# First feed-forward stage: weight low-part splitting for the streamed units divided between the vector and gpsimd engines

A Trainium2 kernel in raw Bass, reviewed for correctness before it was run.

## The reference

~~~python
import math, functools
import jax, jax.numpy as jnp
from jax import lax
import numpy as np
D_MODEL = 1024
BATCH = 1
SEQ = 1024
DEPTH = 1
DEC_BATCH = 8
DEC_SEQ = 1
PAST_LEN = 8192
PAGE_SIZE = 128
MIX_WIDTH = D_MODEL
SB_WIDTH = MIX_WIDTH // 2
SSM_WIDTH = MIX_WIDTH - SB_WIDTH
SB_HEAD_DIM = 64
SB_HEADS = SB_WIDTH // SB_HEAD_DIM
SB_BIAS_INIT = -8.0
SSM_GROUP = 16
SSM_GROUPS = SSM_WIDTH // SSM_GROUP
SSM_STATE = 64
D_FF = 2816
N_MEM = 256
X_HEADS = 4
X_HEAD_DIM = D_MODEL // X_HEADS
Q_BLOCK = 128
EPS = 1e-6
DT_MIN = 0.001
DT_MAX = 0.1
A_RE_CLIP = -1e-4
kernel_name = 'hymba_stickbreak_s5_macaron_step'
F32 = jnp.float32
def rmsnorm(x, g):
    xf = x.astype(F32)
    y = xf * lax.rsqrt(jnp.mean(xf * xf, axis=-1, keepdims=True) + EPS)
    return (y * g.astype(F32)).astype(x.dtype)
def half_ffn(x, g, w_gate, w_up, w_down):
    h = rmsnorm(x, g)
    return x + 0.5 * ((jax.nn.silu(h @ w_gate) * (h @ w_up)) @ w_down)
def sb_weights(z, q_pos, k_pos):
    mask = k_pos[None, :] < q_pos[:, None]
    log_keep = jnp.where(mask, jax.nn.log_sigmoid(-z), 0.0)
    after = lax.cumsum(log_keep, axis=z.ndim - 1, reverse=True) - log_keep
    return jnp.where(mask, jnp.exp(jax.nn.log_sigmoid(z) + after), 0.0)
def sb_prompt(q, k, v, bias):
    b, l, h, d = q.shape
    nb = l // Q_BLOCK
    scale = d ** -0.5
    k_pos = jnp.arange(l)
    bias_f = bias.astype(F32)[None, :, None, None]
    qb = q.reshape(b, nb, Q_BLOCK, h, d).transpose(1, 0, 2, 3, 4)
    qpos = jnp.arange(l).reshape(nb, Q_BLOCK)
    def block(args):
        q_blk, q_p = args
        z = jnp.einsum('bqhd,bkhd->bhqk', q_blk, k).astype(F32) * scale + bias_f
        w = sb_weights(z, q_p, k_pos)
        return jnp.einsum('bhqk,bkhd->bqhd', w.astype(v.dtype), v)
    o = lax.map(block, (qb, qpos))
    return o.transpose(1, 0, 2, 3, 4).reshape(b, l, h * d)
def sb_sample(q, k_new, v_new, bias, k_past, v_past):
    b, l, h, d = q.shape
    past = k_past.shape[1]
    scale = d ** -0.5
    q_pos = past + jnp.arange(l)
    k_pos = jnp.arange(past + l)
    bias_f = bias.astype(F32)[None, :, None, None]
    z = jnp.concatenate([jnp.einsum('bqhd,bkhd->bhqk', q, k_past),
                         jnp.einsum('bqhd,bkhd->bhqk', q, k_new)], axis=-1).astype(F32) * scale + bias_f
    w = sb_weights(z, q_pos, k_pos).astype(v_new.dtype)
    o = (jnp.einsum('bhqk,bkhd->bqhd', w[..., :past], v_past)
         + jnp.einsum('bhqk,bkhd->bqhd', w[..., past:], v_new))
    return o.reshape(b, l, h * d)
def s5_discretize(a_re, a_im, log_dt, b_re, b_im):
    dt = jnp.exp(log_dt.astype(F32))[:, None]
    lam_re = jnp.minimum(a_re.astype(F32), A_RE_CLIP)
    lam_im = a_im.astype(F32)
    mag = jnp.exp(lam_re * dt)
    ab_re = mag * jnp.cos(lam_im * dt)
    ab_im = mag * jnp.sin(lam_im * dt)
    den = lam_re * lam_re + lam_im * lam_im
    nr = ab_re - 1.0
    f_re = (nr * lam_re + ab_im * lam_im) / den
    f_im = (ab_im * lam_re - nr * lam_im) / den
    br = b_re.astype(F32)
    bi = b_im.astype(F32)
    bb_re = f_re[..., None] * br - f_im[..., None] * bi
    bb_im = f_re[..., None] * bi + f_im[..., None] * br
    return ab_re, ab_im, bb_re, bb_im
def _complex_affine_combine(e1, e2):
    a1r, a1i, b1r, b1i = e1
    a2r, a2i, b2r, b2i = e2
    return (a2r * a1r - a2i * a1i, a2r * a1i + a2i * a1r,
            a2r * b1r - a2i * b1i + b2r, a2r * b1i + a2i * b1r + b2i)
def s5_mix(u, s0_re, s0_im, a_re, a_im, log_dt, b_re, b_im, c_re, c_im, d_skip, w_glu, b_glu):
    bsz, l, _ = u.shape
    uf = u.astype(F32)
    ug = uf.reshape(bsz, l, SSM_GROUPS, SSM_GROUP)
    ab_re, ab_im, bb_re, bb_im = s5_discretize(a_re, a_im, log_dt, b_re, b_im)
    bu_re = jnp.einsum('blgc,gpc->blgp', ug, bb_re)
    bu_im = jnp.einsum('blgc,gpc->blgp', ug, bb_im)
    a_r = jnp.broadcast_to(ab_re, bu_re.shape)
    a_i = jnp.broadcast_to(ab_im, bu_im.shape)
    p_re, p_im, s_re, s_im = lax.associative_scan(
        _complex_affine_combine, (a_r, a_i, bu_re, bu_im), axis=1)
    if s0_re is not None:
        s0r = s0_re.astype(F32)[:, None]
        s0i = s0_im.astype(F32)[:, None]
        s_re, s_im = (s_re + p_re * s0r - p_im * s0i,
                      s_im + p_re * s0i + p_im * s0r)
    y = (jnp.einsum('blgp,gcp->blgc', s_re, c_re.astype(F32))
         - jnp.einsum('blgp,gcp->blgc', s_im, c_im.astype(F32)))
    y = y.reshape(bsz, l, SSM_WIDTH) + d_skip.astype(F32) * uf
    g = jax.nn.gelu(y)
    out = g * jax.nn.sigmoid(g @ w_glu.astype(F32) + b_glu.astype(F32))
    return out.astype(u.dtype), s_re[:, -1], s_im[:, -1]
def memory_kv(mem, g_mem, w_xk, w_xv):
    b, m, _ = mem.shape
    hm = rmsnorm(mem, g_mem)
    return ((hm @ w_xk).reshape(b, m, X_HEADS, X_HEAD_DIM),
            (hm @ w_xv).reshape(b, m, X_HEADS, X_HEAD_DIM))
def cross_attend(h, w_xq, w_xo, mem_k, mem_v):
    b, l, _ = h.shape
    q = (h @ w_xq).reshape(b, l, X_HEADS, X_HEAD_DIM)
    s = jnp.einsum('blhd,bmhd->bhlm', q, mem_k).astype(F32) * (X_HEAD_DIM ** -0.5)
    p = jax.nn.softmax(s, axis=-1).astype(mem_v.dtype)
    o = jnp.einsum('bhlm,bmhd->blhd', p, mem_v).reshape(b, l, D_MODEL)
    return o @ w_xo
def layer_step(x, lp, sb_fn, s0_re, s0_im, mem_k, mem_v):
    b, l, _ = x.shape
    x = half_ffn(x, lp['g_ffn1'], lp['w_ffn1_gate'], lp['w_ffn1_up'], lp['w_ffn1_down'])
    h = rmsnorm(x, lp['g_mix'])
    proj = h @ lp['w_in']
    q, k, v, u = jnp.split(proj, [SB_WIDTH, 2 * SB_WIDTH, 3 * SB_WIDTH], axis=-1)
    q = q.reshape(b, l, SB_HEADS, SB_HEAD_DIM)
    k = k.reshape(b, l, SB_HEADS, SB_HEAD_DIM)
    v = v.reshape(b, l, SB_HEADS, SB_HEAD_DIM)
    o_sb = sb_fn(q, k, v, lp['sb_bias'])
    o_ssm, s_re, s_im = s5_mix(u, s0_re, s0_im, lp['ssm_a_re'], lp['ssm_a_im'], lp['ssm_log_dt'],
                               lp['ssm_b_re'], lp['ssm_b_im'], lp['ssm_c_re'], lp['ssm_c_im'],
                               lp['ssm_d'], lp['w_glu'], lp['b_glu'])
    mixed = jnp.concatenate([rmsnorm(o_sb, lp['g_sb_out']), rmsnorm(o_ssm, lp['g_ssm_out'])], axis=-1)
    x = x + mixed @ lp['w_out']
    x = x + cross_attend(rmsnorm(x, lp['g_xattn']), lp['w_xq'], lp['w_xo'], mem_k, mem_v)
    x = half_ffn(x, lp['g_ffn2'], lp['w_ffn2_gate'], lp['w_ffn2_up'], lp['w_ffn2_down'])
    return x, k, v, s_re, s_im
def setup_inputs(seed: int = 0) -> dict:
    key = jax.random.key(seed)
    ks = iter(jax.random.split(key, 48))
    def nrm(shape, scale):
        return jax.random.normal(next(ks), shape, F32) * scale
    def gain(shape):
        return 1.0 + 0.02 * jax.random.normal(next(ks), shape, F32)
    L = DEPTH
    n_pages = PAST_LEN // PAGE_SIZE
    n_used = DEC_BATCH * n_pages
    n_pool = n_used + max(1, n_used // 4)
    dm = D_MODEL ** -0.5
    inp = {}
    inp['x_prompt'] = nrm((BATCH, SEQ, D_MODEL), 1.0)
    inp['x_sample'] = nrm((DEC_BATCH, DEC_SEQ, D_MODEL), 1.0)
    inp['cache_k'] = nrm((L, n_pool, PAGE_SIZE, SB_HEADS, SB_HEAD_DIM), 1.0)
    inp['cache_v'] = nrm((L, n_pool, PAGE_SIZE, SB_HEADS, SB_HEAD_DIM), 1.0)
    inp['state_ssm_re'] = nrm((L, DEC_BATCH, SSM_GROUPS, SSM_STATE), 0.5)
    inp['state_ssm_im'] = nrm((L, DEC_BATCH, SSM_GROUPS, SSM_STATE), 0.5)
    inp['cache_mem_k'] = nrm((L, DEC_BATCH, N_MEM, X_HEADS, X_HEAD_DIM), 1.0)
    inp['cache_mem_v'] = nrm((L, DEC_BATCH, N_MEM, X_HEADS, X_HEAD_DIM), 1.0)
    inp['page_table'] = jax.random.permutation(next(ks), n_pool)[:n_used].reshape(
        DEC_BATCH, n_pages).astype(jnp.int32)
    inp['mem_prompt'] = nrm((BATCH, N_MEM, D_MODEL), 1.0)
    inp['g_ffn1'] = gain((L, D_MODEL))
    inp['w_ffn1_gate'] = nrm((L, D_MODEL, D_FF), dm)
    inp['w_ffn1_up'] = nrm((L, D_MODEL, D_FF), dm)
    inp['w_ffn1_down'] = nrm((L, D_FF, D_MODEL), D_FF ** -0.5)
    inp['g_mix'] = gain((L, D_MODEL))
    inp['w_in'] = nrm((L, D_MODEL, 3 * SB_WIDTH + SSM_WIDTH), dm)
    inp['sb_bias'] = SB_BIAS_INIT + nrm((L, SB_HEADS), 0.1)
    inp['ssm_a_re'] = -0.5 + nrm((L, SSM_GROUPS, SSM_STATE), 0.01)
    inp['ssm_a_im'] = (jnp.pi * jnp.arange(SSM_STATE, dtype=F32))[None, None, :] + nrm(
        (L, SSM_GROUPS, SSM_STATE), 0.01)
    inp['ssm_log_dt'] = jax.random.uniform(next(ks), (L, SSM_GROUPS), F32,
                                           math.log(DT_MIN), math.log(DT_MAX))
    inp['ssm_b_re'] = nrm((L, SSM_GROUPS, SSM_STATE, SSM_GROUP), (2 * SSM_GROUP) ** -0.5)
    inp['ssm_b_im'] = nrm((L, SSM_GROUPS, SSM_STATE, SSM_GROUP), (2 * SSM_GROUP) ** -0.5)
    inp['ssm_c_re'] = nrm((L, SSM_GROUPS, SSM_GROUP, SSM_STATE), (2 * SSM_STATE) ** -0.5)
    inp['ssm_c_im'] = nrm((L, SSM_GROUPS, SSM_GROUP, SSM_STATE), (2 * SSM_STATE) ** -0.5)
    inp['ssm_d'] = nrm((L, SSM_WIDTH), 1.0)
    inp['w_glu'] = nrm((L, SSM_WIDTH, SSM_WIDTH), SSM_WIDTH ** -0.5)
    inp['b_glu'] = nrm((L, SSM_WIDTH), 0.01)
    inp['g_sb_out'] = gain((L, SB_WIDTH))
    inp['g_ssm_out'] = gain((L, SSM_WIDTH))
    inp['w_out'] = nrm((L, MIX_WIDTH, D_MODEL), MIX_WIDTH ** -0.5)
    inp['g_xattn'] = gain((L, D_MODEL))
    inp['g_mem'] = gain((L, D_MODEL))
    inp['w_xq'] = nrm((L, D_MODEL, D_MODEL), dm)
    inp['w_xk'] = nrm((L, D_MODEL, D_MODEL), dm)
    inp['w_xv'] = nrm((L, D_MODEL, D_MODEL), dm)
    inp['w_xo'] = nrm((L, D_MODEL, D_MODEL), dm)
    inp['g_ffn2'] = gain((L, D_MODEL))
    inp['w_ffn2_gate'] = nrm((L, D_MODEL, D_FF), dm)
    inp['w_ffn2_up'] = nrm((L, D_MODEL, D_FF), dm)
    inp['w_ffn2_down'] = nrm((L, D_FF, D_MODEL), D_FF ** -0.5)
    inp['g_final'] = gain((D_MODEL,))
    return inp
def reference(x_prompt, x_sample, cache_k, cache_v, state_ssm_re, state_ssm_im,
              cache_mem_k, cache_mem_v, page_table, mem_prompt,
              g_ffn1, w_ffn1_gate, w_ffn1_up, w_ffn1_down, g_mix, w_in, sb_bias,
              ssm_a_re, ssm_a_im, ssm_log_dt, ssm_b_re, ssm_b_im, ssm_c_re, ssm_c_im,
              ssm_d, w_glu, b_glu, g_sb_out, g_ssm_out, w_out,
              g_xattn, g_mem, w_xq, w_xk, w_xv, w_xo,
              g_ffn2, w_ffn2_gate, w_ffn2_up, w_ffn2_down, g_final):
    dec_b = page_table.shape[0]
    yp, ys = x_prompt, x_sample
    kp_l, vp_l, ks_l, vs_l = [], [], [], []
    srp_l, sip_l, srs_l, sis_l = [], [], [], []
    mkp_l, mvp_l = [], []
    for l in range(DEPTH):
        lp = dict(g_ffn1=g_ffn1[l], w_ffn1_gate=w_ffn1_gate[l], w_ffn1_up=w_ffn1_up[l],
                  w_ffn1_down=w_ffn1_down[l], g_mix=g_mix[l], w_in=w_in[l], sb_bias=sb_bias[l],
                  ssm_a_re=ssm_a_re[l], ssm_a_im=ssm_a_im[l], ssm_log_dt=ssm_log_dt[l],
                  ssm_b_re=ssm_b_re[l], ssm_b_im=ssm_b_im[l], ssm_c_re=ssm_c_re[l],
                  ssm_c_im=ssm_c_im[l], ssm_d=ssm_d[l], w_glu=w_glu[l], b_glu=b_glu[l],
                  g_sb_out=g_sb_out[l], g_ssm_out=g_ssm_out[l], w_out=w_out[l],
                  g_xattn=g_xattn[l], w_xq=w_xq[l], w_xo=w_xo[l],
                  g_ffn2=g_ffn2[l], w_ffn2_gate=w_ffn2_gate[l], w_ffn2_up=w_ffn2_up[l],
                  w_ffn2_down=w_ffn2_down[l])
        mk_p, mv_p = memory_kv(mem_prompt, g_mem[l], w_xk[l], w_xv[l])
        yp, kp, vp, srp, sip = layer_step(yp, lp, sb_prompt, None, None, mk_p, mv_p)
        k_past = cache_k[l][page_table].reshape(dec_b, -1, SB_HEADS, SB_HEAD_DIM)
        v_past = cache_v[l][page_table].reshape(dec_b, -1, SB_HEADS, SB_HEAD_DIM)
        sb_fn = functools.partial(sb_sample, k_past=k_past, v_past=v_past)
        ys, ksm, vsm, srs, sis = layer_step(ys, lp, sb_fn, state_ssm_re[l], state_ssm_im[l],
                                            cache_mem_k[l], cache_mem_v[l])
        kp_l.append(kp); vp_l.append(vp); ks_l.append(ksm); vs_l.append(vsm)
        srp_l.append(srp); sip_l.append(sip); srs_l.append(srs); sis_l.append(sis)
        mkp_l.append(mk_p); mvp_l.append(mv_p)
    y_prompt = rmsnorm(yp, g_final)
    y_sample = rmsnorm(ys, g_final)
    return (y_prompt, y_sample,
            jnp.stack(kp_l), jnp.stack(vp_l), jnp.stack(ks_l), jnp.stack(vs_l),
            jnp.stack(srp_l), jnp.stack(sip_l), jnp.stack(srs_l), jnp.stack(sis_l),
            jnp.stack(mkp_l), jnp.stack(mvp_l))
_drawn_inputs = setup_inputs
def setup_inputs(seed=0):
    import zlib
    import numpy as np
    out = dict(_drawn_inputs(seed))
    spreads = {}
    factors = {'g_ffn1': 5.635,
     'g_mix': 2.701,
     'ssm_a_re': 58.089,
     'b_glu': 37.161,
     'g_sb_out': 96.24,
     'g_ssm_out': 84.588,
     'g_xattn': 44.762,
     'g_mem': 8.319,
     'g_ffn2': 24.536}
    for name, (base, spread) in spreads.items():
        noise = np.random.default_rng([zlib.crc32(name.encode()), seed]).standard_normal(out[name].shape)
        drawn = base * np.exp(spread * noise) if base else spread * noise
        out[name] = __import__('jax').numpy.asarray(drawn.astype(out[name].dtype))
    for name, factor in factors.items():
        out[name] = (out[name] * factor).astype(out[name].dtype)
    return out
~~~

## The kernel before

This version passed the check below.

Parts that the change does not touch are left out, as marked.

~~~python
import math
from contextlib import ExitStack
import concourse.bass as bass
from concourse import mybir
from concourse.alu_op_type import AluOpType as ALU
F32 = mybir.dt.float32
F32R = mybir.dt.float32r
I32 = mybir.dt.int32
ACT = mybir.ActivationFunctionType
AX = mybir.AxisListType
ds = bass.ds
P = 128
EPS = 1e-6
KD = 8
NP = 1024
NS = 8
NT = NP + NS
D = 1024
FF = 2816
RAW_RING = 2
W_RING = 3
PROMPT_TILES = [(0, 512), (512, 512)]
ALL_TILES = [(0, 344), (344, 344), (688, 344)]
PI2_MID = 0.0019350051879882812
PI2_LOW = 2 * math.pi - 6.28125 - PI2_MID
PI_BELOW = 3.1415925
class Stream:
# ... lines 28 to 54 left out
    def hi(self, act, n, c, turn, free=None, used=None):
# ... lines 56 to 63 left out
        act.activation(self.k.whi[(c + self.first) % W_RING][:, 0:self.width], self.slots[s][:, 0:self.width], ACT.Copy).then_inc(self.hi_done, 1)
    def lo(self, dve, n, c):
        dve.wait_ge(self.hi_done, n + 1)
        if isinstance(n, int) and n < self.split_ahead:
# ... lines 68 to 90 left out
class Late:
    def __init__(self, k, name, tiles, src, gain, hi, lo, square=None, acc=None, root=None, mean=None, banks=(), blocks=KD,
                 first=1):
        self.k, self.tiles, self.src, self.gain, self.blocks, self.first_sums = k, tiles, src, gain, blocks, first
        self.has_root = root is not None
        self.hi_, self.lo_, self.square_, self.acc, self.root, self.mean_, self.banks = hi, lo, square, acc, root, mean, banks
        self.hi_done, self.lo_done, self.squared, self.added, self.summed, self.averaged, self.rooted, self.inverse = (
            k.sem(f"{name}_{s}") for s in ("hi_done", "lo_done", "squared", "added", "summed", "averaged", "rooted", "inverse"))
# ... lines 99 to 103 left out
    def hi(self, act, m):
        t, k, t0, n = self.at(m)
        act.activation(self.hi_[:, k, t0:t0 + n], self.src(k, t0, n), ACT.Copy, scale=self.gain(k)).then_inc(self.hi_done, 1)
    def lo(self, v, m):
        t, k, t0, n = self.at(m)
        v.wait_ge(self.hi_done, m + 1)
# ... lines 110 to 158 left out
class Final:
    GROUPS = [(0, 2, P), (2, 3, P), (5, 3, P), (8, 1, NS)]
    TILES_BEFORE = (1, 2, 3, 3)
    GROUP_OF = (0, 0, 1, 1, 1, 2, 2, 2, 3)
    BANKS = 5
    SUM_BANK = (5, 5, 5, 6)
# ... lines 165 to 274 left out
class Project:
    def __init__(self, k, name, count, src, hi, lo, tiles, banks, blocks=KD, late=None, more=(), operand=None, prepared=False):
        self.prepared = prepared
        self.k, self.count, self.src, self.hi_, self.lo_, self.late, self.operand = k, count, src, hi, lo, late, operand
        self.tiles, self.banks, self.blocks = tiles, banks, blocks
        self.w = Stream(k, name, blocks * P, more)
# ... lines 281 to 297 left out
    def act(self, act, drain=None, ahead=True, beside=None):
        T = len(self.tiles)
# ... lines 300 to 331 left out
    def dve_ahead(self, v):
        if not self.late or self.prepared:
            for n in range(3):
                self.w.lo(v, n, n)
            return
        self.w.lo(v, 0, 0)
        later = {self.late.count() - 4: 1, self.late.count() - 1: 2}
        for m in range(self.late.count()):
            self.late.lo(v, m)
            if m in later:
                self.w.lo(v, later[m], later[m])
        if self.late.has_root:
            for t in range(len(self.tiles)):
                self.late.adds(v, t)
    def dve(self, v, drain=None, ahead=True, beside=None):
        T = len(self.tiles)
        def step(n, c, turn):
# ... lines 349 to 354 left out
            if not isinstance(n, int) or n + 3 < self.count:
                self.w.lo(v, n + 3, (c + 3) % 6)
            if beside:
                beside(n)
# ... lines 359 to 361 left out
    def pe(self, pe, beside=None):
        T = len(self.tiles)
# ... lines 364 to 384 left out
class Timetable:
    PER_GROUP = 12
    TICKS = 132
    FROM = (0, 18, 36, 54, 72, 90, 108, 124)
    AFTER = 24
    CHUNKS = 32
    QUADS = 16
    SCORED_HERE = 7
    WEIGHED_HERE = 6
    KEEP, SOFT, SUMS, LATER, TRI, LOGW, WEIGH, VALUES = range(1, 9)
    OWN = COLUMNS = VALUES + QUADS
    STORE = OWN + 1
    ROOM = (26, 22, 19, 29, 26, 29, 19, 29, 12, 19, 19, 19)
# ... lines 398 to 418 left out
class Decode:
    PAGES = 64
    KC = 2
    KR = 4
    VR = 8
# ... lines 424 to 599 left out
class LastKeys:
    SAMPLE = NS - 1
    PAGES = 64
    CHUNKS = 32
    KC = 2
    KR = 4
    FIRST_UNIT, UNITS = 3, 12
# ... lines 607 to 644 left out
class LastWeights:
    PAGES = 64
    BANK = 7
# ... lines 648 to 702 left out
class Values:
    VR = 16
    FIRST = Timetable.WEIGHED_HERE
    COUNT = NS - FIRST
    BANKS = (6, 7)
# ... lines 708 to 715 left out
    FIRST_PAGES = range(VR)
    OTHERS = range(VR, COUNT * 64)
# ... lines 718 to 763 left out
class Kernel:
    SPLIT_AHEAD = {"ffn": 2, "m": 2, "xo": 1}
    FIRST_SLOT = {"m": 1}
# ... lines 767 to 771 left out
    def sem(self, name):
        return self.nc.alloc_semaphore(name=name)
# ... lines 774 to 780 left out
    def persistent(self):
# ... lines 782 to 794 left out
        self.psum = self.ctx.enter_context(nc.psum_tensor("banks", [P, 8 * 512], F32))
# ... lines 796 to 798 left out
        scratch = lambda name, shape: nc.dram_tensor(name, shape, F32).ap()
# ... lines 800 to 805 left out
        self.qs_dram = nc.dram_tensor("qs_scratch", [NS, 512], F32).ap()
        self.xq_dram = nc.dram_tensor("xq_scratch", [NS, D], F32).ap()
        self.us_dram = nc.dram_tensor("us_scratch", [NS, 512], F32).ap()
# ... lines 809 to 840 left out
    def samples_ahead(self):
        nc, a, o, ps, place = self.nc, self.a, self.o, self.ps, self.place
        CH, RING, NFF, FB = 256, 5, FF // 256, FF // P
        T, L, C, G = 16, 8, 16, 32
        SAMPLES = KD * NS
# ... lines 846 to 894 left out
        TURNED, SUMS = small(1)[:, 0:SAMPLES], small(0)[:, 0:NS]
        GAINS_PS, ROW_SUM = ps[3][:, 0:60], ps[6][0:NS, 0:1]
        BANKS_IN = (3, 4, 2, 7)
        KERNELS = lambda c: {8: range(0, 3), 9: range(3, 6), 10: range(6, 8)}.get(c, ())
        TURNS = lambda n: range(4 * n, 4 * n + 4) if n < 2 else ()
# ... lines 900 to 921 left out
        GAINS = ["g_ffn1", "g_mix", "g_xattn", "g_mem", "g_ffn2", "g_final"]
# ... lines 923 to 1359 left out
                            for m in range(4):
                                t_ = i_ // 2 * 4 + m
                                i = mm(b[32 * m:32 * m + C, 0:P], bb[j][r, t_], ck[j][r, t_, 0:L].rearrange("p k c -> p (k c)"),
                                       start=j == 0, stop=j == 1)
                        i.then_inc(q["turned"], 1)
                pre(NFF - 1)
                for n in range(NFF):
                    pe.wait_ge(landed[(DOWN0 + n) % RING], 16 * ((DOWN0 + n) // RING + 1))
                    pe.wait_ge(q["g"], 1)
                    for f in (2 * n, 2 * n + 1):
                        r = 32 * (f % 4)
                        for half_ in range(2):
                            i = mm(ps[3 + half_][r:r + 32, :], gT[:, f], wide_view(DOWN0 + n)[:, f % 2, half_ * 512:(half_ + 1) * 512],
                                   start=f < 4, stop=f >= FB - 4)
                    i.then_inc(q["used"], 1)
                    for i_ in TURNS(n):
                        if i_ == 0:
                            pe.wait_ge(q["v"], self.ssm_gt)
                        b = begin(("g", i_))
                        for m in range(4):
                            i = pe.transpose(b[:, m * P:(m + 1) * P], gt[i_ // 4][:, 4 * (i_ % 4) + m].rearrange("p l c -> p (l c)"), self.ident[:, :])
                        i.then_inc(q["turned"], 1)
                    if n == 6:
                        pe.wait_ge(q["p_inverse"], 5)
                        for tb in range(8):
                            i = mm(ps[tb // 4][:, tb % 4 * P:(tb % 4 + 1) * P], inv[:, tb:tb + 1].to_broadcast([P, P]), self.ident[:, :],
                                   start=True, stop=True)
                            if tb % 4 == 3:
                                i.then_inc(q["p_spread"], 1)
                pe.wait_ge(q["acc_sb"], NFF + 2)
                for k in range(KD):
                    i = mm(TURNED[:, k * NS:(k + 1) * NS], ac[:, 2 + k // 4, k % 4 * P:(k % 4 + 1) * P], sel[:, :], start=True, stop=True)
                i.then_inc(q["delta"], 1)
                pe.wait_ge(q["inverse"], 4)
                def out_rows(b):
                    pe.wait_ge(q["moved"], b + 1)
                    if b == 0:
                        pe.wait_ge(q["taken"], len(order))
                    elif b == 1:
                        pe.wait_ge(q["rooted"], 3)
                    else:
                        pe.wait_ge(q["rows_sb"], b - 1)
                    mm(ps[5 + b % 2][0:NS, :], sel[:, :], ac[:, b], start=True, stop=True).then_inc(q["rows_ps"], 1)
                def first_gate_tile(t):
                    if t == 0:
                        pe.wait_ge(self.lo_ahead["ffn"], 1)
                    pe.wait_ge(q["p_lo"], (t + 1) * KD)
                    for k in range(KD):
                        i = three_passes(pe, ps[t], self.whi[0][:, k * P:(k + 1) * P], self.wlo[0][:, k * P:(k + 1) * P],
                                         self.hhi[:, k, t * 512:(t + 1) * 512], self.hlo[:, k, t * 512:(t + 1) * 512], k == 0, k == KD - 1)
                    i.then_inc(self.ffn_gate_ps, 1)
                for c in range(8):
                    n = IN0 + c
                    pe.wait_ge(landed[n % RING], 16 * (n // RING + 1))
                    for k in range(KD):
                        r = 32 * (k % 4)
                        i = mm(ps[BANKS_IN[c // 2]][r:r + 32, c % 2 * CH:(c % 2 + 1) * CH], hT[:, 1, k], wide_view(n)[:, k], start=k < 4, stop=k >= 4)
                    i.then_inc(q["used"], 1)
                    if c == 1:
                        sums_by_row()
                    if c % 2 and c > 1:
                        out_rows(c // 2 - 1)
                    if c == 4:
                        first_gate_tile(0)
                out_rows(3)
                first_gate_tile(1)
    def ffn1(self):
        nc, a, ps = self.nc, self.a, self.ps
        self.cursor = self.arena
        name, tiles, gate, up, down = "ffn", PROMPT_TILES, a["w_ffn1_gate"], a["w_ffn1_up"], a["w_ffn1_down"]
        T, N, GROUPS, DOWNS, DR = 2, NP, FF // 256, 2 * KD, 2
        plan = Timetable()
        hhi, hlo = self.hhi, self.hlo
        self.cursor += 2 * 4 * KD * N
        ghi = self.at(f"{name}_ghi", [P, 2, N], F32R)
        glo = self.at(f"{name}_glo", [P, 2, N], F32R)
        sg = self.at(f"{name}_silu", [P, T, 512])
        gt = self.at(f"{name}_g", [P, T, 512])
        GATE, UP = (0, 1), (2, 3)
        DOWN = (4, 5, 2, 3, 0, 1, 4, 5, 2, 3, 0, 1, 2, 3, 4, 5)
        last_down = lambda bank: max(m for m in range(DOWNS) if DOWN[m] == bank)
        d = Decode(self, name)
        w = Stream(self, name)
        gate_ps = self.ffn_gate_ps
        up_ps = self.sem(f"{name}_up_ps")
        silu = self.sem(f"{name}_silu")
        g_done = self.sem(f"{name}_g_done")
        g_hi = self.sem(f"{name}_g_hi")
        g_lo = self.sem(f"{name}_g_lo")
        down_ps = self.sem(f"{name}_down_ps")
        drained = self.sem(f"{name}_drained")
        units = [("gate", 0, 0)]
        for i in range(GROUPS):
            units += [("up", i, 0), ("gate", i, 1), ("up", i, 1)]
            if i < GROUPS - 1:
                units += [("gate", i + 1, 0)]
            units += [("down", i, 0), ("down", i, 1)]
        number = {u: n for n, u in enumerate(units)}
        def weight_unit(n):
            kind, i, f = units[n]
            if kind == "down":
                return down.rearrange("(b p) n -> p b n", p=P)[:, i * 2 + f:i * 2 + f + 1, :], 1
            return (gate if kind == "gate" else up).rearrange("(k p) n -> p k n", p=P)[:, :, (i * 2 + f) * P:(i * 2 + f + 1) * P], 8
        def split_in(t):
            i, at = divmod(t, plan.PER_GROUP)
            n = {0: 2, 1: 3, 2: 4, 4: 5, 6: 6, 8: 7}.get(at)
            return [] if n is None or i * 6 + n >= len(units) else [i * 6 + n]
        def freed(n):
            kind, i, f = units[n - 3]
            if kind == "down":
                return down_ps, i * DOWNS + DOWNS + 1
            return (gate_ps if kind == "gate" else up_ps), i * (2 * T) + (f + 1) * T
        ticks = range(plan.TICKS)
        with nc.Block() as block:
            @block.sync
            def _(sp):
                def load(n):
                    if n < len(units):
                        src, parts = weight_unit(n)
                        w.load(sp, n, n % 6, src, parts)
                load(0)
                load(1)
                sp.wait_ge(self.rows_out, 64)
                d.load_tables(sp)
                load(2)
                load(3)
                for n in range(d.KR):
                    d.load_k(sp, n)
                for t in ticks:
                    for n in split_in(t):
                        load(n + RAW_RING)
                    for n in plan.chunks(t):
                        if n + d.KR < plan.SCORED_HERE * plan.CHUNKS:
                            d.load_k(sp, n + d.KR)
                w.next_stage(sp, len(units), "in")
            @block.gpsimd
            def _(pool):
                d.prepare(pool)
                begun = 0
                for t in ticks:
                    until = min(4 * plan.quads_before(t) + d.VR, plan.WEIGHED_HERE * d.PAGES)
                    for n in range(begun, until if t >= plan.FROM[1] + 2 else 0):
                        d.load_v(pool, n)
                        begun = n + 1
            @block.scalar
            def _(act):
                act.sem_inc(silu, T)
                w.hi(act, 0, 0, 1)
                w.hi(act, 1, 1, 1)
                def hi(n):
                    w.hi(act, n, n % 6, n // 2 + 1, *(freed(n) if n >= 3 else (None, None)))
                def silu_tile(i, f, t):
                    act.wait_ge(gate_ps, i * (2 * T) + (f * T + t + 1))
                    act.wait_ge(g_done, i * (2 * T) + (f * T + t + 1))
                    act.activation(sg[:, t], ps[GATE[t]], ACT.Silu).then_inc(silu, 1)
                def g_hi_tile(i, f, t):
                    act.wait_ge(g_done, i * (2 * T) + (f * T + t + 1 + T))
                    act.wait_ge(down_ps, i * DOWNS + 1)
                    act.activation(ghi[:, f, t * 512:(t + 1) * 512], gt[:, t], ACT.Copy).then_inc(g_hi, 1)
                def beside(t):
                    if (b := plan.sample(t, plan.KEEP)) is not None:
                        d.log_keep(act, b)
                    if (b := plan.sample(t, plan.WEIGH)) is not None:
                        d.weights(act, b)
                silu_tile(0, 0, 0)
                silu_tile(0, 0, 1)
                for t in ticks:
                    i, at = divmod(t, plan.PER_GROUP)
                    if (b := plan.weighed(t, plan.STORE)) is not None:
                        d.store(act, b)
                    if at in (2, 3):
                        g_hi_tile(i, 0, at - 2)
                    elif at in (6, 7):
                        g_hi_tile(i, 1, at - 6)
                    for n in split_in(t):
                        hi(n)
                    if at in (3, 4):
                        silu_tile(i, 1, at - 3)
                    elif at in (7, 8) and i + 1 < GROUPS:
                        silu_tile(i + 1, 0, at - 7)
                    beside(t)
                for t in range(plan.TICKS, plan.TICKS + plan.AFTER):
                    if (b := plan.weighed(t, plan.STORE)) is not None:
                        d.store(act, b)
                    beside(t)
                act.wait_ge(self.weights_kept, 16 * (plan.SCORED_HERE - plan.WEIGHED_HERE))
            @block.vector
            def _(v):
                w.credits_dve(v)
                v.sem_inc(g_done, T)
                v.sem_inc(g_lo, T)
                w.lo(v, 0, 0)
                w.lo(v, 1, 1)
                def g_tile(i, f, t):
                    v.wait_ge(up_ps, i * (2 * T) + (f * T + t + 1))
                    v.wait_ge(silu, i * (2 * T) + (f * T + t + 1 + T))
                    v.wait_ge(g_lo, i * (2 * T) + (f * T + t + 1))
                    v.tensor_tensor(gt[:, t], sg[:, t], ps[UP[t]], ALU.mult).then_inc(g_done, 1)
                def g_lo_tile(i, f, t):
                    v.wait_ge(g_hi, i * (2 * T) + (f * T + t + 1))
                    part = slice(t * 512, (t + 1) * 512)
                    v.tensor_tensor(glo[:, f, part], gt[:, t], ghi[:, f, part].bitcast(F32), ALU.subtract).then_inc(g_lo, 1)
                def beside(t):
                    if (b := plan.sample(t, plan.SOFT)) is not None:
                        d.softplus(v, b)
                    if (b := plan.sample(t, plan.LATER)) is not None:
                        d.later_pages(v, b)
                    if (b := plan.sample(t, plan.LOGW)) is not None:
                        d.log_weights(v, b)
                    if (b := plan.weighed(t, plan.OWN)) is not None:
                        d.own_heads(v, b)
                def drain(i, m):
                    tile, k = divmod(m, KD)
                    x = self.xT[:, k, tile * 512:(tile + 1) * 512]
                    v.wait_ge(down_ps, i * DOWNS + (m + 2))
                    v.scalar_tensor_tensor(out=x, in0=ps[DOWN[m]], scalar=0.5, in1=x, op0=ALU.mult,
                                           op1=ALU.add).then_inc(drained, 1)
                for t in ticks:
                    i, at = divmod(t, plan.PER_GROUP)
                    chunks = iter(plan.chunks(t))
                    tiles_down = iter(range(4 * (at - 8), 4 * (at - 7)) if at >= 8 else ())
                    def drain_next():
                        m = next(tiles_down, None)
                        if m is not None:
                            drain(i, m)
                    def score_next():
                        n = next(chunks, None)
                        if n is not None:
                            d.score(v, n)
                            drain_next()
                            d.score_heads(v, n)
                            drain_next()
                    if at in (1, 2):
                        g_tile(i, 0, at - 1)
                    elif at in (5, 6):
                        g_tile(i, 1, at - 5)
                    for n in split_in(t):
                        w.lo(v, n, n % 6)
                    beside(t)
                    score_next()
                    if at in (2, 3):
                        g_lo_tile(i, 0, at - 2)
                    elif at in (6, 7):
                        g_lo_tile(i, 1, at - 6)
                    score_next()
                    score_next()
                    for m in tiles_down:
                        drain(i, m)
                    if (b := plan.sample(t, 0)) is not None:
                        d.add_bias(v, b)
                for t in range(plan.TICKS, plan.TICKS + plan.AFTER):
                    beside(t)
            @block.tensor
            def _(pe):
                pe.sem_inc(down_ps, 1)
                def unit_tile(kind, i, f, t):
                    is_up = kind == "up"
                    n = number[kind, i, f]
                    if t == 0:
                        w.ready(pe, n)
                    pe.wait_ge(g_done if is_up else silu, i * (2 * T) + (f * T + t + 1))
                    bank = (UP if is_up else GATE)[t]
                    if is_up and f == 0 and i:
                        pe.wait_ge(drained, (i - 1) * DOWNS + last_down(bank) + 1)
                    elif not is_up and f == 1 and i:
                        pe.wait_ge(drained, (i - 1) * DOWNS + last_down(bank) + 1)
                    for k in range(KD):
                        last = three_passes(pe, ps[bank], self.whi[n % 3][:, k * P:(k + 1) * P],
                                            self.wlo[n % 3][:, k * P:(k + 1) * P], hhi[:, k, t * 512:(t + 1) * 512],
                                            hlo[:, k, t * 512:(t + 1) * 512], k == 0, k == KD - 1)
                    last.then_inc(up_ps if is_up else gate_ps, 1)
                def down_tile(i, m):
                    t, k = divmod(m, KD)
                    n0 = number["down", i, 0]
                    if m == 0:
                        w.ready(pe, n0)
                        w.ready(pe, n0 + 1)
                    if k == 0:
                        pe.wait_ge(g_lo, i * (2 * T) + (2 * T + t + 1))
                    before = [x for x in range(m) if DOWN[x] == DOWN[m]]
                    if before:
                        pe.wait_ge(drained, i * DOWNS + before[-1] + 1)
                    elif DOWN[m] in GATE:
                        units_of_gate = min(2 * i + 3, 2 * GROUPS)
                        pe.wait_ge(silu, units_of_gate * T + DOWN[m] - GATE[0] + 1)
                    elif DOWN[m] in UP:
                        pe.wait_ge(g_done, i * (2 * T) + (T + DOWN[m] - UP[0] + 1 + T))
                    elif i:
                        pe.wait_ge(drained, (i - 1) * DOWNS + last_down(DOWN[m]) + 1)
                    for f in range(2):
                        j = three_passes(pe, ps[DOWN[m]], self.whi[(n0 + f) % 3][:, k * P:(k + 1) * P],
                                         self.wlo[(n0 + f) % 3][:, k * P:(k + 1) * P], ghi[:, f, t * 512:(t + 1) * 512],
                                         glo[:, f, t * 512:(t + 1) * 512], f == 0, f == 1)
                    j.then_inc(down_ps, 1)
                def beside(t):
                    for n in plan.quads(t):
                        d.weigh(pe, n)
                    if (b := plan.weighed(t, plan.COLUMNS)) is not None:
                        d.columns(pe, b)
                    if (b := plan.sample(t, plan.SUMS)) is not None:
                        d.page_sums(pe, b)
                    if (b := plan.sample(t, plan.TRI)) is not None:
                        d.within_page(pe, b)
                for t in ticks:
                    i, at = divmod(t, plan.PER_GROUP)
                    if at < 6:
                        unit_tile(("up", "gate", "up")[at // 2], i, (0, 1, 1)[at // 2], at % 2)
                    elif at < 8:
                        if i + 1 < GROUPS:
                            unit_tile("gate", i + 1, 0, at - 6)
                    else:
                        for m in range(4 * (at - 8), 4 * (at - 7)):
                            down_tile(i, m)
                    beside(t)
                for t in range(plan.TICKS, plan.TICKS + plan.AFTER):
                    beside(t)
    def seven_operands(self, name):
        H, KH = NT // 2, KD // 2
        block = KH * H * 4 / 1024
        where = {"b11": (4, 5), "t2": (6, 7), "t3": (0, 1), "t4": (2, 12), "b21": (3, 8), "t1": (9, 13), "b22": (10, 11)}
        hi = [self.place(f"{name}_{x}_hi", [P, KH, H], block * h, F32R) for x, (h, _) in where.items()]
        lo = [self.place(f"{name}_{x}_lo", [P, KH, H], block * l, F32R) for x, (_, l) in where.items()]
        sums = {x: self.place(f"{name}_{x}", [P, KH, H], block * (16 if x == "t3" else l)) for x, (_, l) in where.items()}
        return hi, lo, [sums[x] for x in where], self.place(f"{name}_acc", [P, 3, 344], 14 * block)
    def seven_ahead(self, proj, gain):
        tiles = ALL_TILES
        H, KH = NT // 2, KD // 2
        B11, T2, T3, T4, _, T1, _ = range(7)
        hi, lo, total, acc = self.seven = self.seven_operands("ffn2")
        b12 = self.place("xo_next_b12", [P, KH, H], 15 * KH * H * 4 / 1024)
        square = self.place("xo_next_square", [P, 3, 344], 14 * KH * H * 4 / 1024 + 4.03125)
        b11_hi, b11_lo, b12_in, t1_sum, t2_sum, t2_hi, t2_lo, t3_sum, t4_sum, squared, added = (self.sem(f"xo_next_{n}") for n in (
            "b11_hi", "b11_lo", "b12_in", "t1_sum", "t2_sum", "t2_hi", "t2_lo", "t3_sum", "t4_sum", "squared", "added"))
        x = self.xT
        g = lambda k: self.gains[:, gain, k:k + 1]
        def act(eng):
            def beside(n):
                for t, (t0, size) in enumerate(tiles):
                    eng.wait_ge(proj.drained, len(proj.banks) + 3 * n + t + 1)
                    j = 3 * (n - 1) + t
                    if j >= 3:
                        eng.wait_ge(added, j - 2)
                    eng.activation(square[:, j % 3, 0:size] if n else acc[:, t, 0:size], x[:, n, t0:t0 + size], ACT.Square).then_inc(squared, 1)
                k = n % KH
                if n < KH:
                    eng.activation(hi[B11][:, k], x[:, k, 0:H], ACT.Copy, scale=g(k)).then_inc(b11_hi, 1)
                    eng.activation(b12[:, k], x[:, k, H:NT], ACT.Copy, scale=g(k)).then_inc(b12_in, 1)
                else:
                    eng.wait_ge(t2_sum, k + 1)
                    eng.activation(hi[T2][:, k], total[T2][:, k], ACT.Copy).then_inc(t2_hi, 1)
            return beside
        def dve(v):
            def beside(n):
                k = n % KH
                if n >= KH:
                    v.wait_ge(proj.drained, len(proj.banks) + 3 * n + 3)
                    v.scalar_tensor_tensor(out=total[T2][:, k], in0=x[:, n, H:NT], scalar=g(n), in1=total[T1][:, k], op0=ALU.mult,
                                           op1=ALU.add).then_inc(t2_sum, 1)
                    v.scalar_tensor_tensor(out=total[T3][:, k], in0=x[:, n, H:NT], scalar=g(n), in1=b12[:, k], op0=ALU.mult,
                                           op1=ALU.subtract).then_inc(t3_sum, 1)
                    v.wait_ge(t2_sum, k + 1)
                    v.scalar_tensor_tensor(out=total[T4][:, k], in0=x[:, n, 0:H], scalar=g(n), in1=total[T2][:, k], op0=ALU.mult,
                                           op1=ALU.subtract).then_inc(t4_sum, 1)
                    v.wait_ge(t2_hi, k + 1)
                    v.wait_ge(t4_sum, k + 1)
                    v.tensor_tensor(lo[T2][:, k], total[T2][:, k], hi[T2][:, k].bitcast(F32), ALU.subtract).then_inc(t2_lo, 1)
                for t, (t0, size) in enumerate(tiles):
                    j = 3 * (n - 1) + t
                    if n:
                        v.wait_ge(squared, 3 * n + t + 1)
                        if n > 1:
                            v.wait_ge(added, j - 2)
                        v.tensor_tensor(acc[:, t, 0:size], acc[:, t, 0:size], square[:, j % 3, 0:size], ALU.add).then_inc(added, 1)
                if n < KH:
                    v.wait_ge(b11_hi, k + 1)
                    v.scalar_tensor_tensor(out=lo[B11][:, k], in0=x[:, k, 0:H], scalar=g(k), in1=hi[B11][:, k].bitcast(F32), op0=ALU.mult,
                                           op1=ALU.subtract).then_inc(b11_lo, 1)
                    v.wait_ge(b12_in, k + 1)
# ... lines 1738 to 1741 left out
    def ffn_by_seven(self, name, gate, up, down, gain):
        a, ps = self.a, self.ps
        tiles = ALL_TILES
        T, N = len(tiles), NT
        GROUPS = FF // 256
        TILES_DOWN = KD * T
        H, S, KH = NT // 2, NT // 4, KD // 2
        OPS, LOS, COMBOS = 14, 16, 26
# ... lines 1750 to 1772 left out
        DOWN = 3 * [6, 7, 2, 3, 4, 5] + 3 * [6, 7]
        X, Y, Z = (self.psum[:, b * 512:(b + 2) * 512].rearrange("p (a n) -> p a n", a=2)[:, :, 0:S] for b in (0, 2, 4))
        SLOT = [[X, Y, Z, Y, X, Z, Y], [X, Z, Y, Z, X, Y, Z]]
# ... lines 1776 to 1782 left out
        SOURCE = [a11, a11, a21, a22, a12, s1[:, :], a12]
        SUM_FOR = [None, 3, 2, None, None, 1, 4]
        SUMS, FS = 8, ((1, 0), (0, 0), (1, 1), (0, 1))
# ... lines 1786 to 2183 left out
    def attention(self):
# ... lines 2185 to 2187 left out
        PAIRS, BLOCKS, HALF = 4, 8, 512
        STEPS = PAIRS * BLOCKS
        SLOTS = 3
        EDGE = NP
# ... lines 2192 to 2207 left out
        MASKED = -1e30
        names = ("bias_in", "signed", "consts", "edges", "z_ps", "kept", "chance", "scanned", "weighted", "turned", "taken",
                 "k_rows", "v_rows", "pv", "out_sb", "zeros")
        S = {n: self.sem(f"at_{n}") for n in names}
# ... lines 2212 to 2427 left out
    def ssm(self):
        nc, a, o, ps = self.nc, self.a, self.o, self.ps
        T, L, C, G = 16, 8, 16, 32
        XW, SW = P + 40, P + 1
# ... lines 2432 to 2444 left out
        X = self.X
        t = [place(f"s_t{i}", [P, T // 2 * P], at) for i, at in enumerate((99, 103, 48, 56))]
        S = [place("s_S0", [P, T, SW], 24), nc.alloc_sbuf_tensor_at("s_S1", [P, T, SW], F32, offset=self.x_offset + 22 * 1024)]
# ... lines 2448 to 2472 left out
        EARLY = 4
# ... lines 2474 to 2482 left out
        with nc.Block() as block:
# ... lines 2484 to 2579 left out
            def _(v):
# ... lines 2581 to 2598 left out
                H = T // 2
# ... lines 2600 to 2643 left out
                for n in range(2):
                    glu.w.lo(v, n, n)
                for t_, (t0, n) in enumerate(ALL_TILES):
                    v.wait_ge(q["split_hi"], t_ + 1)
                    v.tensor_tensor(glo[:, :, t0:t0 + n], gT[:, :, t0:t0 + n], ghi[:, :, t0:t0 + n].bitcast(F32),
                                    ALU.subtract).then_inc(q["split_lo"], 1)
                    if t_ == 0:
                        glu.w.lo(v, 2, 2)
                v.wait_ge(q["ystores"], 64)
                v.wait_ge(q["taken"], kinds["turn"] + 9)
                def beside_gate(n):
                    if n == 0:
                        for m in range(KD):
                            m_late.lo(v, m)
                        m_late.adds(v, 0)
                    if n == 2:
# ... lines 2660 to 2760 left out
    def memory(self):
        nc, a, o, ps = self.nc, self.a, self.o, self.ps
        NM = 256
# ... lines 2764 to 2776 left out
        NORMS = [(1, 0), (1, 1), (1, 2), (0, 0)]
# ... lines 2778 to 2781 left out
        with nc.Block() as block:
# ... lines 2783 to 2829 left out
            def _(pe):
# ... lines 2831 to 2837 left out
                for i in range(8):
# ... lines 2839 to 2844 left out
                    ins.then_inc(turned, 1)
    def add_product(self, name, weight, hi, lo, next_stage, late=None, after=None, ahead=None):
        nc, a = self.nc, self.a
        proj = Project(self, name, KD, lambda n, c, half: a[weight].rearrange("(k p) n -> p k n", p=P)[:, :, ds(n * P, P)],
                       hi, lo, ALL_TILES, [0, 1, 2, 3, 4, 5], late=late)
        act_ahead, dve_ahead = ahead(proj) if ahead else (None, None)
        with nc.Block() as block:
# ... lines 2852 to 2871 left out
    def mix(self):
        place = self.place
        hi = place("mix_hi", [P, KD, NT], 0, F32R)
        lo = place("mix_lo", [P, KD, NT], 81, F32R)
        late = Late(self, "mix_n", ALL_TILES, lambda k, t0, n: (self.oT, self.ossm)[k // 4][:, k % 4, t0:t0 + n],
                    lambda k: self.gains[:, 6, k:k + 1], hi, lo)
        self.add_product("mix", "w_out", hi, lo, "xq", late, lambda sp: sp.wait_ge(self.memory_stored, 32))
    def cross_queries(self):
        nc, a, place = self.nc, self.a, self.place
# ... lines 2881 to 2909 left out
    def cross(self):
        nc, a, ps, place = self.nc, self.a, self.ps, self.place
        GR, HEADS, NM, SCALE = 8, 4, 256, 1.0 / 16
# ... lines 2913 to 2936 left out
        REDUCED_IN = {2: (0,), 3: (1,), 4: (2,), 5: (3, 4), 6: (5,), 7: (6, 7)}
# ... lines 2938 to 3141 left out
_INS = ["x_prompt", "x_sample", "cache_k", "cache_v", "state_ssm_re", "state_ssm_im", "cache_mem_k", "cache_mem_v",
# ... lines 3143 to 3146 left out
_OUTS = [("y_prompt", (1024, 1024), (1, 1024, 1024)), ("y_sample", (8, 1024), (8, 1, 1024)),
# ... lines 3148 to 3152 left out
_SHAPES = {"x_prompt": (1024, 1024), "x_sample": (8, 1024), "cache_k": (640, 128, 512), "cache_v": (640, 128, 512),
# ... lines 3154 to 3158 left out
def kernel(**inputs):
# ... lines 3160 to 3165 left out
    for name in _INS:
        x = _np.ascontiguousarray(inputs[name]).reshape(_shape(name, _np.asarray(inputs[name])))
        arrays[f"in_{name}_dram"] = x
        a[name] = nc.dram_tensor(f"in_{name}_dram", x.shape, _mybir.dt.from_np(x.dtype), kind="ExternalInput").ap()
    for name, shape, _ in _OUTS:
        o[name] = nc.dram_tensor(f"out_{name}_dram", shape, F32, kind="ExternalOutput").ap()
# ... lines 3172 to 3175 left out
~~~

## The change

The first feed-forward stage splits each streamed weight block into a high part, made on the scalar engine, and a low remainder, made until now on the vector engine. The vector engine also carries gating, draining and the decode scores there, so the change gives the low split of every unit in `split_in(t)` to gpsimd, which otherwise only prepares tables and starts value loads. Units 0 and 1, prepared before the stage, keep their bookkeeping on the vector engine. The tick at which each unit is split stays the same.

~~~diff
--- before.py
+++ after.py
@@ -1496,8 +1496,10 @@
             def _(pool):
                 d.prepare(pool)
                 begun = 0
                 for t in ticks:
+                    for n in split_in(t):
+                        w.lo(pool, n, n % 6)
                     until = min(4 * plan.quads_before(t) + d.VR, plan.WEIGHED_HERE * d.PAGES)
                     for n in range(begun, until if t >= plan.FROM[1] + 2 else 0):
                         d.load_v(pool, n)
                         begun = n + 1
@@ -1592,10 +1594,8 @@
                     if at in (1, 2):
                         g_tile(i, 0, at - 1)
                     elif at in (5, 6):
                         g_tile(i, 1, at - 5)
-                    for n in split_in(t):
-                        w.lo(v, n, n % 6)
                     beside(t)
                     score_next()
                     if at in (2, 3):
                         g_lo_tile(i, 0, at - 2)
~~~

## The check

The check is the build for the chip, then a run in the instruction-level simulator with its race detector on. The run must end, and the outputs must be finite and agree with the reference within bounds. The ways it can end:

A. it passes
B. a data race: two accesses to the same memory (SBUF, PSUM or DRAM) that nothing orders, a PSUM bank conflict among them
C. a semaphore race: a wait that different increments can meet, or an increment or clear that is not ordered with a wait and can change what the wait sees
D. deadlock or hang: instructions wait on each other for ever, whether the build finds the cycle, the simulator stops, or the run times out
E. NaN or inf turns up in an output or on the way
F. wrong values: finite, but they differ from the reference by more than the check allows
G. a read of memory that was never written or still holds another tile's data, or an access out of bounds
H. the build refuses the kernel: no space, an operand or instruction that the hardware rules do not allow, or a check of the builder such as low-precision accumulation
I. the chip stops the program with an error

## The review, before the run

**Semaphore counts of the weight stream (least trusted).** Before the change every increment of the stream's low-done count in this stage apparently came from one in-order engine. The vector engine ran `w.credits_dve(v)`, `w.lo(v, 0, 0)`, `w.lo(v, 1, 1)` and all later units. A wait for a given count could then be met in only one way.

Now the vector engine gives the credits and units 0 and 1, and gpsimd gives units 2 to 65. The body of `lo` is partly left out. `dve.wait_ge(self.hi_done, n + 1)` and the branch `n < self.split_ahead` suggest that units 0 and 1 only raise the count (`SPLIT_AHEAD["ffn"]` is 2), and that later units subtract and then raise it.

The question is whether gpsimd's increment for unit 2 is ordered after the vector engine's increment for unit 1.
- Gpsimd runs `d.prepare(pool)`, then at t=0 `w.lo(pool, 2, 2)`, which waits for `hi_done` to reach 3.
- The scalar engine's `hi(2)` has `free=None`. Its predecessors are `w.hi` 0 and 1 and two `silu_tile` calls. Those need `g_done` at 1 and 2, which `v.sem_inc(g_done, T)` supplies before either `w.lo(v, ...)`.
- `hi(2)` also needs `load(2)` to have landed. With `RAW_RING = 2` that load reuses raw slot 0, so it needs unit 0's release, not unit 1's.

No visible edge runs from unit 1's increment to unit 2's. With C credits, the count C+2 is meant to be C plus units 0 and 1, but C plus units 0 and 2 also reaches it. `load(3)` on sync and `w.ready(pe, 1)` at tick 0 would wait for that count, and neither is ordered before gpsimd's unit 2. In practice unit 1's increment comes far earlier, because unit 2 needs a DMA, so values should stay right. A detector that judges by ordering can still report it. A detector that joins every increment already seen at `load(2)` would accept it.

**Weight rings.** `wlo[n % 3]` is rewritten only after `hi(n)` has waited on `freed(n)`. For example unit 4 waits for `up_ps` at 2, and unit 8 for `down_ps` at 17. Gpsimd's wait on `hi_done` inherits that order. A raw slot is reloaded by `load(n + RAW_RING)` after unit n's release. Safe, apart from the count above.

**Coverage.** There are 1 + 11·5 + 10 = 66 units. `split_in` yields 6i+2 to 6i+7 over 11 groups of 12 ticks, bounded by `len(units)`, so units 2 to 65 come exactly once. The `n % 6` argument is unchanged.

**Deadlock.** Splits at offsets 0, 1, 2, 4, 6, 8 serve matmuls starting at offsets 2, 4, 6, 8, 8 and the next group's 0. On gpsimd the split precedes `d.load_v` within a tick. Those loads are bounded by `plan.quads_before(t)`, so they wait on earlier tensor-engine ticks. Those ticks need only splits already issued on gpsimd. Sync's `load(n + 2)` waits on the same tick's split. No cycle found. `d.prepare(pool)` now precedes unit 2, and its tables are requested by sync before `load(2)`.

**Data and PSUM.** The low split touches raw slots, `whi` and `wlo`, all in SBUF, so the Trainium skill's "GPSIMD Engine Reference" ban on PSUM is not met. No gpsimd instruction reads another's split result, so that page's warning about ordering between the Q7 cores does not apply either.

**Operands and numerics.** An elementwise fp32 subtraction exists on gpsimd. The output is probably float32r, as the high part is. Whether the builder takes that dtype from this engine is not shown, and is a small build risk. The arithmetic is otherwise the same.

**Stage end.** The last wait of `w.next_stage(sp, len(units), "in")` needs the full total, which all contributors must reach. Likely safe.

Chances: A 31%, B 4%, C 52%, D 3%, E 1%, F 2%, G 1%, H 5%, I 1%.

Forecast: C.

## The result

The version failed with a semaphore race.

~~~text
SemaphoreRace: Pool (I-8543) increments semaphore 167:ffn_lo_done from 4 to 5 and is not ordered after PE (I-16677)'s wait for it >= 4, which can be met by DVE (I-14984) (incremented it to 4) and also by this update: on hardware the wait may pass after either.
~~~

## The repair

A later version passed the same check. Against the failing version:

~~~diff
--- before.py
+++ after.py
@@ -1488,20 +1488,23 @@
                 for t in ticks:
                     for n in split_in(t):
                         load(n + RAW_RING)
                     for n in plan.chunks(t):
                         if n + d.KR < plan.SCORED_HERE * plan.CHUNKS:
                             d.load_k(sp, n + d.KR)
                 w.next_stage(sp, len(units), "in")
             @block.gpsimd
             def _(pool):
+                w.credits_dve(pool)
+                w.lo(pool, 0, 0)
+                begun = 0
+                w.lo(pool, 1, 1)
                 d.prepare(pool)
-                begun = 0
                 for t in ticks:
                     for n in split_in(t):
                         w.lo(pool, n, n % 6)
                     until = min(4 * plan.quads_before(t) + d.VR, plan.WEIGHED_HERE * d.PAGES)
                     for n in range(begun, until if t >= plan.FROM[1] + 2 else 0):
                         d.load_v(pool, n)
                         begun = n + 1
             @block.scalar
             def _(act):
@@ -1541,23 +1544,20 @@
                         silu_tile(i + 1, 0, at - 7)
                     beside(t)
                 for t in range(plan.TICKS, plan.TICKS + plan.AFTER):
                     if (b := plan.weighed(t, plan.STORE)) is not None:
                         d.store(act, b)
                     beside(t)
                 act.wait_ge(self.weights_kept, 16 * (plan.SCORED_HERE - plan.WEIGHED_HERE))
             @block.vector
             def _(v):
-                w.credits_dve(v)
                 v.sem_inc(g_done, T)
                 v.sem_inc(g_lo, T)
-                w.lo(v, 0, 0)
-                w.lo(v, 1, 1)
                 def g_tile(i, f, t):
                     v.wait_ge(up_ps, i * (2 * T) + (f * T + t + 1))
                     v.wait_ge(silu, i * (2 * T) + (f * T + t + 1 + T))
                     v.wait_ge(g_lo, i * (2 * T) + (f * T + t + 1))
                     v.tensor_tensor(gt[:, t], sg[:, t], ps[UP[t]], ALU.mult).then_inc(g_done, 1)
                 def g_lo_tile(i, f, t):
                     v.wait_ge(g_hi, i * (2 * T) + (f * T + t + 1))
                     part = slice(t * 512, (t + 1) * 512)
                     v.tensor_tensor(glo[:, f, part], gt[:, t], ghi[:, f, part].bitcast(F32), ALU.subtract).then_inc(g_lo, 1)
~~~

## Which parts matter

Each of these was run through the same check:

- only the part of the repair at lines 1497 to 1498 (from `d.prepare(pool)`) of the failing version: failed with a semaphore race ("SemaphoreRace: PE (I-16684) waits for semaphore $167 ffn_lo_done >= 4, which can be met by Pool (I-8520) (incremented it to 2), DVE (I-14983) (incremented it to 4) and also by Pool (I-8520) (incremented it to 2), DVE (I-14983) (incremented it to 4), DVE (I-14988) (incremented it to 7): on hardware the wait may pass after either.")
- only the part of the repair at lines 1550 to 1554 (from `w.credits_dve(v)`) of the failing version: deadlocked ("DeadlockException: Deadlock detected! / simulate(): machine quiescent with 18 timeline(s) still parked — deadlock: /   core 0 I-14436: parked on SemWait { wait: SyncWait { sync_type: semaphore, id: 114, ant_name: Some("ffn_ahead0"), wait_mode: sem_ge_imm, wait_value: Some(32), wait_reg: None }, receive_overhead_ns: 8 }")

## Why

The low splits of one stream raise one semaphore, `ffn_lo_done`, and its waiters read the count as "units 0 to n are released". That reading holds only if the increments come in unit order. The change sent the increments through two engines, and no visible line orders gpsimd's unit 2 after the vector engine's unit 1.

**The lines.** The vector engine kept `w.credits_dve(v)`, `w.lo(v, 0, 0)` and `w.lo(v, 1, 1)`. Gpsimd received `w.lo(pool, n, n % 6)` for `split_in(t)`, which begins with unit 2 at t=0.

**The arithmetic.** The body of `credits_dve` is left out. The printed counts fit credits worth 2, then one count per unit: unit 0 to 3, unit 1 to 4, unit 2 to 5. In the message DVE takes the count to 4 and Pool takes it from 4 to 5. These fit unit 1 on the vector engine and unit 2 on gpsimd.

The tensor engine's wait for 4 fits `w.ready(pe, n)` for unit 1, `("up", 0, 0)`, its first tile at tick 0. That wait means credits, unit 0 and unit 1. Credits, unit 0 and unit 2 also make 4.

**Why nothing orders them.** Gpsimd's unit 2 waits for `hi_done` to reach 3, that is, for the scalar engine's `hi(2)`. That step has `free=None`. The two `silu_tile` calls before it need `gate_ps` at 1 and 2, which `first_gate_tile` raises in the code before this stage, and `v.sem_inc(g_done, T)`, which stands ahead of `w.lo(v, 0, 0)`. No visible line makes unit 2 wait for unit 1's increment or for the tensor engine's wait. In the simulated run the increments came in the intended order. The detector objects because that order is not enforced.

**What the repair does.** It has two halves, and the runs of parts show that both are needed.
- Adding credits and units 0 and 1 on gpsimd alone still races. Both engines then grant credits. Pool takes the count to 2 and DVE to 4, so the wait for 4 can be met with no unit released, if these are the two credit grants. The two figures fit that.
- Removing the three vector lines alone deadlocks. No printed line then grants credits or releases units 0 and 1.

A likely chain for the deadlock, in code order, runs as follows. Sync's `load(2)` wants a release. The scalar engine's `hi(2)` wants that load. Gpsimd's unit 2 wants `hi_done` at 3 and would give the next release. The one parked wait printed is for 32 on semaphore 114, which the message names `ffn_ahead0`; that fits a second DMA into one raw slot of this stream. The code that allocates and waits on that semaphore is left out, so this reading is not settled.

Together the halves put every increment of this stage's count on gpsimd, in program order. The wait for 4 can then be met only after unit 1. This restores the single in-order producer of the passing version, so it cures the fault and does not merely hide it from the check.

**What has nothing to do with it.** Moving `begun = 0` changes only a Python variable. Whether the three calls must stand before `d.prepare(pool)` is not run. `v.sem_inc(g_done, T)` and `v.sem_inc(g_lo, T)` stay on the vector engine and raise other semaphores. Returning unit 2 onward to the vector engine would give back the version that passed. Making gpsimd's unit 2 wait for unit 1's increment might also do, but is not run.

## On a chip

By the tool's message, the tensor engine's wait on hardware may pass on gpsimd's increment instead of the vector engine's, so unit 1 could be used before its release. Unit 2 must first be loaded and its high part made, so that order looks unlikely. Whether wrong weights would result depends on what `lo` does for units below `split_ahead`, which is left out.

## The review in hindsight

The forecast was right, and so was the mechanism. The deciding step was to ask, for one count shared by two engines, which increments can reach it: "No visible edge runs from unit 1's increment to unit 2's", followed by "C plus units 0 and 2 also reaches it". It also named `w.ready(pe, 1)` at tick 0 as a wait that could be met in either way. That fits the reported tensor-engine wait, with C equal to 2.

The trace of `hi(2)` back through `free=None` and `g_done` closed the obvious way in which an ordering might have existed. The review also named sync's `load(3)`, which the message does not mention, so that part is neither confirmed nor refuted.

The 31% on a pass rested on a detector that joins every increment already seen at `load(2)`. The result shows that any such path did not order the increment after the wait. No step of the review is shown to be wrong.

## What to carry to other kernels

When part of a stream of work moves to another engine, list every increment of the semaphores that the stream raises, including opening credits and units prepared ahead. A cumulative `wait_ge` names particular work only if no set of increments that leaves that work out can reach the count. Unless the two engines' increments are ordered with each other, move all of the producers together: in the runs above, adding them on the new engine without removing the old ones raced, and removing the old ones without adding them deadlocked. Being later in the simulated run is not an ordering.
